# A change to a kernel

A Trainium2 kernel in raw Bass. Each change is traced through the code before it is run; then its result is given, and at the end why.

## The inputs

From the reference program:

~~~python
D_MODEL = 1024
BATCH = 1
SEQ = 128
DEPTH = 1
DEC_BATCH = 1
DEC_SEQ = 2048
PAST_LEN = 128
GRID_W = 64
D_MIX = D_MODEL
D_ATT = D_MIX // 2
D_CONV = D_MIX - D_ATT
HEAD_DIM = 64
V_DIM = 2 * HEAD_DIM
N_ATT_HEADS = D_ATT // V_DIM
CONV_W = 3
ROPE_FREQS = HEAD_DIM // 4
ROPE_BASE = 10000.0
Q_BLOCK = 128
EPS = 1e-6
SPLITS = (D_ATT, D_ATT, D_ATT, D_ATT, D_CONV, D_CONV, D_CONV, D_CONV)
D_IN = sum(SPLITS)
kernel_name = "hymba_diffattn_shortconv_dit_step"
_drawn_inputs = setup_inputs
def setup_inputs(seed: int = 0) -> dict:
    key = jax.random.key(seed)
    ks = jax.random.split(key, 20)
    f = jnp.float32
    nrm = lambda k, s, sc: jax.random.normal(k, s, f) * sc
    return {
        "x_prompt": nrm(ks[0], (BATCH, SEQ, D_MODEL), 1.0),
        "x_sample": nrm(ks[1], (DEC_BATCH, DEC_SEQ, D_MODEL), 1.0),
        "cache_k": nrm(ks[2], (DEC_BATCH, DEPTH, PAST_LEN, N_ATT_HEADS, 2, HEAD_DIM), 1.0),
        "cache_v": nrm(ks[3], (DEC_BATCH, DEPTH, PAST_LEN, N_ATT_HEADS, V_DIM), 1.0),
        "c": nrm(ks[4], (DEC_BATCH, D_MODEL), 1.0),
        "c_ctx": nrm(ks[5], (D_MODEL,), 1.0),
        "norm_w": 1.0 + nrm(ks[6], (DEPTH, D_MODEL), 0.02),
        "w_ada": nrm(ks[7], (DEPTH, D_MODEL, 3 * D_MODEL), 0.5 * D_MODEL ** -0.5),
        "b_ada": nrm(ks[8], (DEPTH, 3 * D_MODEL), 0.02),
        "w_in": nrm(ks[9], (DEPTH, D_MODEL, D_IN), D_MODEL ** -0.5),
        "q_norm_w": 1.0 + nrm(ks[10], (DEPTH, HEAD_DIM), 0.02),
        "k_norm_w": 1.0 + nrm(ks[11], (DEPTH, HEAD_DIM), 0.02),
        "lambda_q1": nrm(ks[12], (DEPTH, HEAD_DIM), 0.1),
        "lambda_k1": nrm(ks[13], (DEPTH, HEAD_DIM), 0.1),
        "lambda_q2": nrm(ks[14], (DEPTH, HEAD_DIM), 0.1),
        "lambda_k2": nrm(ks[15], (DEPTH, HEAD_DIM), 0.1),
        "subln_w": 1.0 + nrm(ks[16], (DEPTH, V_DIM), 0.02),
        "conv_w": nrm(ks[17], (DEPTH, CONV_W, D_CONV), CONV_W ** -0.5),
        "conv_b": nrm(ks[18], (DEPTH, D_CONV), 0.02),
        "w_out": nrm(ks[19], (DEPTH, D_MIX, D_MODEL), D_MIX ** -0.5),
    }
def setup_inputs(seed=0):
    import zlib
    import numpy as np
    out = dict(_drawn_inputs(seed))
    spreads = {}
    factors = {'cache_k': 8.0,
     'cache_v': 8.0,
     'norm_w': 2.843,
     'q_norm_w': 8.0,
     'k_norm_w': 2.739,
     'lambda_q1': 8.0,
     'lambda_k1': 4.597,
     'lambda_q2': 64.0,
     'lambda_k2': 8.0,
     'subln_w': 64.0,
     'conv_b': 26.682}
    for name, (base, spread) in spreads.items():
        noise = np.random.default_rng([zlib.crc32(name.encode()), seed]).standard_normal(out[name].shape)
        drawn = base * np.exp(spread * noise) if base else spread * noise
        out[name] = __import__('jax').numpy.asarray(drawn.astype(out[name].dtype))
    for name, factor in factors.items():
        out[name] = (out[name] * factor).astype(out[name].dtype)
    return out
~~~

## The kernel

This version passes the check below. Parts that the changes do not touch are left out, as marked.

~~~python
import math
from contextlib import ExitStack
import numpy as np
import concourse.bass as bass
from concourse import mybir
F32 = mybir.dt.float32
F32R = mybir.dt.float32r
ALU = mybir.AluOpType
ACT = mybir.ActivationFunctionType
AX = mybir.AxisListType
P = 128
D = 1024
DJ = D // P
SAMPLE, PROMPT, CACHE = 2048, 128, 128
T = SAMPLE + PROMPT
KEYS = SAMPLE + CACHE
KCOLS = KEYS + PROMPT
H = 4
HD = 64
N = 512
NG = -(-T // N)
GW = -(-T // (NG * 64)) * 64
GROUPS = [(g * GW, min(GW, T - g * GW)) for g in range(NG)]
# ... lines 24 to 26 left out
XGROUPS = [(g * XG, XG) for g in range(SAMPLE // XG)] + [(SAMPLE, PROMPT)]
KT = KEYS // P
TILES = T // P
EPS = 1e-6
LAM_INIT = 0.8 - 0.6 * math.exp(-0.3 * 0)
BANKS = 5
# ... lines 33 to 35 left out
QT = SAMPLE // P
NORM_AT = {2: 0, 4: 1, 5: 2, 6: 3}
ITS = H * QT // 4
TGROUPS = [(0, 4), (4, 4), (8, 4), (12, 4), (16, 1)]
PIECES = [(0, 1024), (1024, SAMPLE), (SAMPLE, KEYS)]
S_COMB, S_TR, S_PV, S_OUT = 2, 3, 5, 7
NT = H * QT
def wait(eng, sem, value):
    if isinstance(value, int) and value <= 0:
        return
# ... lines 46 to 52 stand in the diff
    with ctx:
        def sb(name, shape, dt=F32, c=ctx):
            return c.enter_context(nc.sbuf_tensor(name, shape, dt))
        def sem(name):
            return ctx.enter_context(nc.semaphore(name))
        ps = ctx.enter_context(nc.psum_tensor("ps", [P, 8, N], F32))
# ... lines 59 to 65 left out
        sc = sb("sc", [P, DJ, 2])
# ... lines 67 to 90 left out
        with ExitStack() as bctx:
            kb = sb("kb", [P, 2, 2, KEYS], F32R, bctx)
            qb = sb("qb", [P, 4, 2, 2, P], F32R, bctx)
# ... lines 94 to 110 stand in the diff
            sb("pad0", [P, 2 * KEYS - 2 * DJ * P - H * N], F32, cctx)
            wo = sb("wo", [P, DJ, 2, DJ, P], F32R, cctx)
# ... lines 113 to 120 left out
        xs = scr[:, 0:4096].rearrange("p (b j t) -> p b j t", b=2, j=DJ)
        xsq = scr[:, 4096:6144].rearrange("p (j t) -> p j t", j=DJ)
# ... lines 123 to 128 stand in the diff
        sig = scr[:, 0:2 * N].rearrange("p (b n) -> p b n", b=2)
        gs, ccs, cc_, chi, clo = (scr[:, i * N:(i + 1) * N] for i in range(2, 7))
# ... lines 131 to 133 left out
        gcb = scr[:, g0:g0 + T]
        def useq(tg):
            c0, n = GROUPS[tg]
            return [(ub, c0, slice(0, n))] if tg < TG else [(ub, c0, slice(0, SPLIT)), (up, 0, slice(SPLIT, n))]
# ... lines 138 to 143 left out
        s_raw2 = [sem(f"s_raw2{i}") for i in range(2)]
        s_craw = sem("s_craw")
        s_rope = sem("s_rope")
        stored = sem("stored")
        q_stored = [sem(f"q_stored{i}") for i in range(2)]
        aux_stored = sem("aux_stored")
        lam_ch = sem("lam_ch")
        lam_e = sem("lam_e")
# ... lines 152 to 155 left out
        sum_mm = sem("sum_mm")
# ... lines 157 to 164 left out
        z_mm = sem("z_mm")
        z_used = sem("z_used")
        hi_ready = sem("hi_ready")
# ... lines 168 to 174 stand in the diff
        zr_ready = sem("zr_ready")
        sig_ready = sem("sig_ready")
        cvc = sem("cvc")
        tapped = sem("tapped")
        s_p = sem("s_p")
        s_k = sem("s_k")
        s_v = [sem(f"s_v{i}") for i in range(2)]
        s_q = [sem(f"s_q{i}") for i in range(4)]
        pr_mm = sem("pr_mm")
        pr_v = sem("pr_v")
        pr_a = sem("pr_a")
# ... lines 186 to 200 left out
        e0_done = sem("e0_done")
# ... lines 202 to 209 stand in the diff
        c_raw = [sem(f"c_raw{i}") for i in range(2)]
# ... lines 211 to 227 left out
        V_UNITS = TILES
# ... lines 229 to 231 left out
        XN = len(XGROUPS)
# ... lines 233 to 236 left out
        def f32(ap):
            return ap.bitcast(F32)
        def r32(ap):
            return ap.bitcast(F32R)
        def v_tiles(g):
            return range(max(0, 2 * g - 3), 2 * g - 1) if g < XN else range(2 * g - 3, TILES)
        def trbank(g):
            cnt = TGROUPS[g][1]
            return ps[:, 5 + g % 2, 0:cnt * P] if g < 4 else ps[:, 4, 2 * P:(2 + cnt) * P]
        @block.sync
        def _(sp):
# ... lines 248 to 252 left out
            def load_ada(hf):
                wait(sp, mod_mm, hf - 1)
# ... lines 255 to 257 left out
            sp.dma_start(vraw.rearrange("p (h t) -> p h t", h=H),
                         a["cache_k"].rearrange("h p t -> p h t")).then_inc(s_craw, 16)
            load_ada(1)
            sp.dma_start(xs[:, 0], a["xT"][:, :, 0:XG]).then_inc(s_x[0], 16)
            sp.wait_ge(hi_ready, 1)
            sp.wait_ge(lo_ready, 1)
# ... lines 264 to 276 stand in the diff
            load_w(1, 1)
# ... lines 278 to 284 left out
            for g in range(1, XN + 1):
                if g + 1 < XN:
# ... lines 287 to 292 left out
                if g == XN:
                    sp.wait_ge(hlo_ready, XN)
# ... lines 295 to 307 stand in the diff
                    if u == 2:
# ... lines 309 to 314 left out
                    if u == NG - 1:
                        sp.dma_start(a["new_k"][h], qt1[u % 2][:, SPLIT:n]).then_inc(aux_stored, 16)
                    sp.wait_ge(q_lo, QK_UNITS * h + u + 1)
                    dst = spill["k"] if u < NG else spill["q"]
                    for hl, src in ((0, qhi), (1, qlo)):
                        sp.dma_start(dst[h, hl, :, c0:c0 + n], src[u % 2][:, 0:n]).then_inc(q_stored[u % 2], 16)
            def load_q(t, head, col):
                for ver in range(2):
                    for hl in range(2):
                        half = HD * (hl ^ ver)
                        sp.dma_start(f32(qb[half:half + HD, t, ver]),
                                     spill["q"][head, hl, :, col:col + P].rearrange("(m d) t -> d m t", m=2))\
                            .then_inc(s_q[t], 16)
            def load_k(head):
                for hl in range(2):
                    for k0, k1, c0 in ((0, SAMPLE, 0), (SAMPLE, KEYS, T)):
                        sp.dma_start(f32(kb[HD * hl:HD * hl + HD, head % 2, :, k0:k1]),
# ... lines 332 to 339 stand in the diff
                        for ver in range(2):
                            half = HD * (hl ^ ver)
                            sp.dma_start(f32(qp[half:half + HD, ver, 2 * head:2 * head + 2]),
                                         spill["q"][head, hl, :, SAMPLE:T].rearrange("(m d) t -> d m t", m=2))\
                                .then_inc(s_p, 16)
# ... lines 345 to 351 stand in the diff
                for hl, src in ((0, chi), (1, clo)):
                    sp.dma_start(spill["cv"][f, hl, :, c0:c0 + n], src[:, 0:n]).then_inc(stored, 16)
            for f in range(H):
                c = CVC + CV * f
                for tg in range(NG):
# ... lines 357 to 366 left out
                    sp.wait_ge(z_used, CV0 + CV_UNITS * f + CV * tg + 1)
                    sp.dma_start(spill["ga"][f, :, c0:c0 + n], gs[:, 0:n]).then_inc(aux_stored, 16)
                    if tg == TG and f + 1 < H:
                        sp.wait_ge(w_lo, c + 6)
                        load_w(c + 7, 0)
# ... lines 372 to 378 stand in the diff
            load_k(0)
            store_conv(H - 1, TG - 1)
            load_q(1, 0, P)
            load_q(2, 0, 2 * P)
            store_conv(H - 1, TG)
# ... lines 384 to 390 stand in the diff
                wait(sp, c_wlo, n - 1)
                sp.dma_start(worw[:, n % 2], a["w_out"][n]).then_inc(c_raw[n % 2], 16)
            for it in range(ITS):
                head = it // 4
                for t in range(4):
# ... lines 396 to 401 left out
                    if it % 4 == 0 and head > 0 and t == 3:
                        sp.wait_ge(pv_mm, 4 * it - 1)
                        load_v(head, 0)
                    if it % 4 == 1 and head > 0 and t == 0:
                        sp.wait_ge(pv_mm, 4 * (it - 1))
# ... lines 407 to 459 left out
        def _(pool):
# ... lines 461 to 463 left out
            def qk_unit(h, u, unit=True, lo=True):
                k = QK_UNITS * h + u
                b = u % 2
                if unit:
                    n = GROUPS[u % NG][1]
                    t1, t2 = qt1[b][:, 0:n], qt2[b][:, 0:n]
                    cols = slice(GROUPS[u % NG][0], GROUPS[u % NG][0] + n)
# ... lines 471 to 522 left out
        def _(pe):
            def sums(k, n, lhsT, parts, bank):
                pe.wait_ge(sq_ready, k + 1)
                wait(pe, std_ready, k - 1)
                for j, part in enumerate(parts):
                    mm = pe.matmul(ps[:, bank, 0:n], lhsT, part, start=(j == 0), stop=(j == len(parts) - 1))
                mm.then_inc(sum_mm, 1)
            def passes(out, slot_of, rhs_of):
                todo = [(0, 0), (0, 1), (1, 0)]
                for i, (l, r) in enumerate(todo):
                    for j in range(DJ):
                        mm = pe.matmul(out, slot_of(l, j), rhs_of(r, j),
# ... lines 535 to 537 left out
            def mod_turn(hf):
                pe.wait_ge(mod_cp, hf + 1)
                for i in range(4 * hf, 4 * hf + 4):
                    mm = pe.transpose(ps[:, 7, 2 * i:2 * i + 2], modr[0:2, i * P:(i + 1) * P], ident[0:2, 0:2])
                mm.then_inc(mod_tr, 1)
            pe.wait_ge(sc_ready, 1)
            for hf in range(6):
                pe.wait_ge(s_wada[hf % 2], 16 * (hf // 2 + 1))
                wait(pe, mod_cp, hf - 4)
                for j in range(DJ):
                    mm = pe.matmul(ps[0:2, hf % BANKS, :], sc[:, j], wad[:, hf % 2, :, j, :],
# ... lines 549 to 586 left out
            with pe.Fori(0, H) as f:
                for tg in range(NG):
                    c0, n = GROUPS[tg]
                    for s in range(CV):
                        if tg == 0:
                            pe.wait_ge(w_lo, CVC + CV * f + s + 1)
                        pe.wait_ge(z_used, CV0 + CV_UNITS * f + CV * tg + s - 4)
                        passes(ps[:, (CV0 + s) % BANKS, 0:n], lambda l, j: w[:, CV_SLOT[s], l, j, :],
                               lambda r, j: hT[:, r, j, c0:c0 + n])
            def prompt_scores():
                pe.wait_ge(s_p, 16 * (6 * H + 1))
                pe.wait_ge(exp_done, 4 * NT)
                for m in range(2 * H):
                    for ver in range(2):
                        mm = pe.matmul(ps[:, m // 4, (m % 4) * P:(m % 4 + 1) * P], qp[:, ver, m], kp[:, m],
                                       start=(ver == 0), stop=(ver == 1))
                mm.then_inc(pr_mm, 1)
            def prompt_transposes():
                pe.wait_ge(pr_v, 7)
                for h in range(H):
# ... lines 607 to 635 stand in the diff
                for ver in range(2):
                    for c0 in range(k0, k1, N):
# ... lines 638 to 640 left out
                        mm = pe.matmul(out[:, c0 - k0:c1 - k0], qb[:, t, ver, m], keys, start=(ver == 0), stop=(ver == 1))
                return mm
            def step(it, t, sc=True, tr=True, tr_last=True, pv=True):
                n = 4 * it + t
                for p in range(4):
                    if sc:
                        if p == 0:
                            pe.wait_ge(s_q[t], 64 * (it + 1))
                            if t == 0:
                                pe.wait_ge(s_k, 64 * (it // 4 + 1))
                        wait(pe, exp_done, 4 * n + p - 1)
                        pair = ps[:, 2 * (p % 2):2 * (p % 2) + 2, :].rearrange("p c n -> p (c n)")
                        scores(it, t, pair, p // 2, *PIECES[p % 2]).then_inc(s_pair, 1)
                    if p == 0 and tr_last:
                        if sc or n == NT:
                            pe.wait_ge(expc_done, n)
                        transposes(n - 1 - S_TR, (t - 1 - S_TR) % 4, 4)
                    if pv:
# ... lines 659 to 676 stand in the diff
            for it in range(2):
                for t in range(4):
                    n = 4 * it + t
                    step(it, t, tr=n >= S_TR, tr_last=n > S_TR, pv=n >= S_PV)
            with pe.Fori(2, ITS) as it:
                for t in range(4):
                    step(it, t)
            prompt_scores()
            for n in range(NT, NT + S_PV):
# ... lines 686 to 690 left out
            def csums(k, n):
                pe.wait_ge(c_sq, k + 1)
                wait(pe, c_std, k - 1)
                pe.matmul(ps[:, 6 + k % 2, 0:n], ones, csq[:, k % 2, 0:n], start=True, stop=True).then_inc(c_sum, 1)
            def out_half(tg, o, half):
# ... lines 696 to 705 left out
                js = range(H) if half else range(H, DJ)
                for i, (l, r) in enumerate(((0, 0), (0, 1), (1, 0))):
                    for j in js:
                        mm = pe.matmul(ps[:, k % 4, 0:n], wo[:, o, l, j], mix[:, tg % 2, r, j, 0:n],
# ... lines 710 to 724 left out
        def _(act):
            act.wait_ge(s_const, 48)
            act.activation(sc[:].rearrange("p j v -> p (j v)"), c_in, ACT.Silu).then_inc(sc_ready, 1)
            act.wait_ge(lam_ch, 2)
            act.activation(lamt[:, 2:4], lamt[:, 0:2], ACT.Exp).then_inc(lam_e, 1)
            act.wait_ge(s_craw, 16)
            act.activation(r32(vhi), vraw, ACT.Copy).then_inc(hi_ready, 1)
            def w_split(c, buf, slot, ordinal):
                act.wait_ge(s_raw[buf], 16 * ordinal)
# ... lines 734 to 754 stand in the diff
                mod_copy(hf)
            def x_root(g):
                n = XGROUPS[g][1]
                act.wait_ge(sum_mm, g + 1)
                wait(act, rstd_ready, g)
                act.activation(xstd[:, 0:n], ps[:, 5 + g % 2, 0:n], ACT.Sqrt, scale=1.0 / D, bias=eps[:])\
# ... lines 761 to 766 left out
            for c in range(4):
                if c < 2:
                    w_split(c, c, c, 1)
                else:
                    act.wait_ge(s_raw2[c - 2], 16)
                    act.activation(w[:, c, 0], raw2[:, c - 2], ACT.Copy).then_inc(w_hi, 1)
            for g in range(XN):
                c0, n = XGROUPS[g]
                v = 0 if c0 < SAMPLE else 1
                tiles = list(v_tiles(g))
# ... lines 777 to 785 left out
                if 0 < g < XN - 1:
                    x_square(g + 1)
                for t in tiles[-1:]:
                    v_hi(t)
                if g + 1 < XN:
                    x_root(g + 1)
                if g == 1:
# ... lines 793 to 799 stand in the diff
                b = u % 2
                if sq:
                    n = GROUPS[u % NG][1]
                    act.wait_ge(z_mm, QK0 + k + 1)
                    act.wait_ge(sum_mm, XN + k - 1)
                    act.activation(qsq[b][:, 0:n], ps[:, (QK0 + u) % BANKS, 0:n], ACT.Square).then_inc(sq_ready, 1)
                if root:
                    n = GROUPS[(u - 1) % NG][1]
                    act.wait_ge(sum_mm, XN + k)
                    act.wait_ge(z_used, QK0 + k - 2)
                    act.activation(qrs[1 - b][:, 0:n], ps[:, 5 + (XN + u - 1) % 2, 0:n], ACT.Sqrt,
                                   scale=1.0 / HD, bias=eps[:]).then_inc(std_ready, 1)
                if u == 1 and sq:
                    act.wait_ge(z_mm, QK0 + QK_UNITS * h)
                    w_split(QKC + 2 * h + 1, 1, 0, 2 + h)
                if u == 6:
                    act.wait_ge(z_mm, QK0 + QK_UNITS * h + NG)
# ... lines 817 to 832 left out
            def conv(f, last):
# ... lines 834 to 836 left out
                for tg in range(NG):
                    n = GROUPS[tg][1]
                    for s in range(2):
                        act.wait_ge(z_mm, CV0 + CV_UNITS * f + CV * tg + s + 1)
                        act.wait_ge(z_used, CV0 + CV_UNITS * f + CV * (tg - 1) + s + 1)
                        act.activation(sig[:, s, 0:n], ps[:, (CV0 + s) % BANKS, 0:n], ACT.Sigmoid).then_inc(sig_ready, 1)
                if not last:
                    w_split(0, 0, CV_SLOT[0], 9 + 3 * f)
                    act.wait_ge(z_mm, CV0 + CV_UNITS * f + CV_UNITS - 3)
                    w_split(0, 1, CV_SLOT[1], 8 + 2 * f)
            conv(0, False)
            with act.Fori(1, H - 1) as f:
                conv(f, False)
            conv(H - 1, True)
            def prompt_exp():
                act.wait_ge(pr_v, 2)
# ... lines 853 to 859 stand in the diff
                act.wait_ge(pr_a, 3)
                act.dma_start(spill["att"][:, :, SAMPLE:T].rearrange("h p t -> p h t"),
                              pro[:].rearrange("p (h t) -> p h t", h=H)).then_inc(aux_stored, 16)
# ... lines 863 to 875 stand in the diff
                wait(act, att_stored[pb], 16 * (it - (2 if t == 1 else 1)))
                act.activation(atto[:, pb], ps[:, 7, pb * 2 * P:(pb + 1) * 2 * P], ACT.Copy).then_inc(att_evac, 1)
            def att_store(it, t):
# ... lines 879 to 882 left out
                if isinstance(it, int):
                    dst = spill["att"][u // 4, :, q0:q0 + 2 * P]
# ... lines 885 to 887 left out
            def step(it, t, sc=True, tr=True, tr_last=True, out=True):
                n = 4 * it + t
                b = t % 2
                for p in range(4):
                    m, c = p // 2, p % 2
                    if out and p == 0:
                        att_out(it, t)
                    if sc and p == 3:
                        act.wait_ge(mxc_done, n + 1)
                        wait(act, a_ready, 2 * (n - 1))
                        for mc in range(2):
                            dst = e0[:, t] if mc == 0 else e1[:, b]
                            em = act.activation(dst[:, SAMPLE:KEYS], ps[:, 4, mc * P:(mc + 1) * P], ACT.Exp,
                                                bias=stt[:, b, 0, 3 * mc + 2:3 * mc + 3],
                                                accum_out=stt[:, b, 1, 3 * mc + 2:3 * mc + 3])
                        em.then_inc(expc_done, 1)
                    if sc:
                        act.wait_ge(mx_done, 4 * n + p + 1)
                        if p == 0:
                            wait(act, t_mm, 5 * (n - 3))
                        if p == 2:
                            wait(act, a_ready, 2 * (n - 1) - 1)
                        if p == 3:
                            wait(act, a1_ready, n - 1)
                        dst = e0[:, t] if m == 0 else e1[:, b]
                        act.activation(dst[:, c * 1024:(c + 1) * 1024],
                                       ps[:, 2 * c:2 * c + 2, :].rearrange("p c n -> p (c n)"), ACT.Exp,
# ... lines 915 to 925 stand in the diff
            for it in range(3):
                for t in range(4):
                    n = 4 * it + t
                    step(it, t, tr=n >= S_TR, tr_last=n > S_TR, out=n >= S_OUT and t % 2 == 1)
            with act.Fori(3, ITS) as it:
                for t in range(4):
                    step(it, t, out=t % 2 == 1)
            for n in range(NT, NT + S_OUT - 1):
# ... lines 934 to 939 left out
                if n == NT + 2:
                    act.wait_ge(a_ready, 2 * NT)
                    act.wait_ge(a1_ready, NT)
# ... lines 943 to 979 left out
        def _(dve):
# ... lines 981 to 988 left out
            dve.tensor_tensor(lamt[:, 4:5], lamt[:, 3:4], lamt[:, 2:3], ALU.subtract).then_inc(lam_ch, 1)
            dve.wait_ge(lam_ch, 6)
            dve.tensor_scalar(lamc[:, 1:2], lamt[:, 4:5], -LAM_INIT, None, ALU.add).then_inc(lam_ch, 1)
            def cache_lo(i):
# ... lines 993 to 1005 stand in the diff
                wait(dve, xn_ready, g)
                dve.reciprocal(xrstd[:, 0:n], xstd[:, 0:n]).then_inc(rstd_ready, 1)
            dve.wait_ge(s_x[0], 16)
# ... lines 1009 to 1021 stand in the diff
                                      b_ada.rearrange("p (n o) -> p n o", o=1).to_broadcast([P, 24, 2]), ALU.add)\
# ... lines 1023 to 1031 left out
                c0 = XGROUPS[g][0]
                dve.tensor_copy(hT[:, 0, :, c0:c0 + n], x).then_inc(hhi_ready, 1)
# ... lines 1034 to 1051 stand in the diff
                comp = 1 - u // NG
                k = QK_UNITS * h + u
                b = u % 2
                rs, zn = qrs[b][:, 0:n], qzn[b][:, 0:n]
                dve.wait_ge(std_ready, XN + k + 1)
                dve.reciprocal(rs, rs).then_inc(rstd_ready, 1)
                dve.wait_ge(rstd_ready, XN + k + 1)
                wait(dve, p_t1, k)
                wait(dve, sh_ready, k - 1)
                dve.scalar_tensor_tensor(zn, ps[:, (QK0 + u) % BANKS, 0:n], qks[:, comp:comp + 1], rs,
                                         ALU.mult, ALU.mult).then_inc(z_used, 1)
                wait(dve, zr_ready, k)
                dve.wait_ge(z_used, QK0 + k + 1)
# ... lines 1065 to 1082 left out
            def conv_group(f, tg):
# ... lines 1084 to 1088 left out
                for i in range(3):
                    if i:
                        dve.wait_ge(cvc, base + i)
                    for seq, o, cols in useq(tg):
                        u = seq[:, o + i:o + i + cols.stop - cols.start]
                        if i == 0:
                            tap = dve.tensor_scalar(cc_[:, cols], u, wcol(0), wcol(3), ALU.mult, ALU.add)
                        else:
                            tap = dve.scalar_tensor_tensor(cc_[:, cols], u, wcol(i), cc_[:, cols], ALU.mult, ALU.add)
                    tap.then_inc(cvc, 1)
# ... lines 1099 to 1105 stand in the diff
            def conv(f, last):
                dve.wait_ge(cvc, 4 + 6 * NG * f)
# ... lines 1108 to 1110 left out
                for tg in range(NG):
# ... lines 1112 to 1115 left out
                    dve.wait_ge(aux_stored, 16 * (1 + H) + 16 * (NG * f + tg))
                    dve.tensor_tensor(gs[:, 0:n], z[0], sig[:, 0, 0:n], ALU.mult).then_inc(z_used, 1)
                    dve.wait_ge(sig_ready, 2 * (NG * f + tg) + 2)
                    g = gcb[:, c0:c0 + n]
                    dve.tensor_tensor(g, z[1], sig[:, 1, 0:n], ALU.mult).then_inc(z_used, 1)
                    dve.wait_ge(z_mm, z0 + 3)
                    dve.wait_ge(z_used, z0 + 2)
# ... lines 1123 to 1148 left out
            def prompt_maps():
                scores_p = maps(ps[:, 0:2, :].rearrange("p c n -> p (c n)"))
                dve.wait_ge(pr_mm, 1)
                dve.tensor_reduce(stp[:, 0], scores_p, AX.X, ALU.max).then_inc(pr_v, 1)
                dve.wait_ge(pr_v, 1)
                dve.tensor_tensor(maps(ep[:]), scores_p, wide(stp[:, 0]), ALU.subtract).then_inc(pr_v, 1)
                dve.wait_ge(pr_a, 1)
                dve.tensor_reduce(stp[:, 1], maps(ep[:]), AX.X, ALU.add).then_inc(pr_v, 1)
                dve.wait_ge(pr_v, 3)
                dve.reciprocal(stp[:, 2], stp[:, 1]).then_inc(pr_v, 1)
                dve.wait_ge(pr_v, 4)
                dve.tensor_tensor(stp[:, 3].rearrange("p (h m) -> p h m", m=2),
                                  stp[:, 2].rearrange("p (h m) -> p h m", m=2),
                                  lamc[:].rearrange("p (o m) -> p o m", o=1).to_broadcast([P, H, 2]), ALU.mult)\
                    .then_inc(pr_v, 1)
                dve.wait_ge(pr_v, 5)
                dve.tensor_tensor(maps(ep[:]), maps(ep[:]), wide(stp[:, 3]), ALU.mult).then_inc(pr_v, 1)
                dve.wait_ge(pr_v, 6)
# ... lines 1167 to 1185 stand in the diff
                dve.scalar_tensor_tensor(e0[:, t, k0:k1], e0[:, t, k0:k1], stt[:, t % 2, 7, c:c + 1],
                                         e1[:, t % 2, k0:k1], ALU.mult, ALU.add).then_inc(a_ready, 1)
            def bc(x):
# ... lines 1189 to 1195 stand in the diff
                    m, c = p // 2, p % 2
                    if sc:
                        dve.wait_ge(s_pair, 4 * n + p + 1)
                        if p == 0:
                            wait(dve, coef_done, n - 1)
                        dve.tensor_reduce(stt[:, b, 0, 3 * m + c:3 * m + c + 1],
                                          ps[:, 2 * c:2 * c + 2, :].rearrange("p c n -> p (c n)"), AX.X, ALU.max,
                                          negate=True).then_inc(mx_done, 1)
                    if p == 0 and comb:
                        combine(n - S_COMB, (t - S_COMB) % 4, 0)
                    if p == 0 and den:
                        dve.wait_ge(f_done, n)
# ... lines 1208 to 1225 stand in the diff
                        dve.tensor_reduce(stt[:, b, 5, 2:4], stt[:, b, 0, :].rearrange("p (m c) -> p m c", m=2), AX.X,
                                          ALU.min).then_inc(gm_done, 1)
                        dve.wait_ge(gm_done, n + 1)
                        dve.tensor_tensor(three(stt[:, b, 2, :]), bc(stt[:, b, 5, 2:4]), three(stt[:, b, 0, :]),
                                          ALU.subtract).then_inc(d_done, 1)
                    if p == 2 and comb:
                        combine(n - S_COMB, (t - S_COMB) % 4, 2)
                    if sc and p == 2:
                        dve.wait_ge(s_ctx, n + 1)
# ... lines 1235 to 1246 stand in the diff
                    prompt_maps()
                if n == NT + 2:
# ... lines 1249 to 1255 stand in the diff
                n = GROUPS[tg][1]
# ... lines 1257 to 1294 left out
def _rope_tables():
# ... lines 1296 to 1303 left out
    for p in range(P):
        d = p % HD
        half, lower, i = d // 32, d % 32 < 16, d % 16
# ... lines 1307 to 1313 left out
def kernel(**inputs):
# ... lines 1315 to 1317 left out
    def cols(v):
# ... lines 1319 to 1328 left out
    small = np.concatenate([
        cols(x["norm_w"][0]), np.tile(x["q_norm_w"][0], 2)[:, None], np.tile(x["k_norm_w"][0], 2)[:, None],
# ... lines 1331 to 1352 left out
    for name, shape in (("y", [DJ, P, T]), ("new_k", [H, P, PROMPT]), ("new_v", [P, H * P])):
# ... lines 1354 to 1358 left out
    new_v = np.asarray(r["out_new_v"]).reshape(1, 1, PROMPT, H, P)
    return (np.ascontiguousarray(y[SAMPLE:])[None], np.ascontiguousarray(y[:SAMPLE])[None],
            np.ascontiguousarray(new_k), np.ascontiguousarray(new_v))
~~~

## The check

Each version is built for the chip and then run in the instruction-level simulator with its race detector on. The run must end, and the outputs must be finite and agree with the reference within bounds. A version can fail by a data race, a semaphore race, a deadlock, NaN or inf, wrong values, a read of memory that it has not written, or a refusal by the build. The simulator fills memory that was never written with NaN and refuses most reads of bytes that still belong to an earlier tile. The race detector takes semaphore waits and drains, with what follows from them, as order. Queue order serves between TensorE's matmuls and transposes, except in the row-tile case below; on another engine it does not order a compute instruction's write after an earlier compute instruction's read, whatever the distance. It also counts as data races, when nothing orders them, two engines on one PSUM bank and 32-partition quadrant, reads included; two matmuls from different row tiles of one tiling mode into one bank and quadrant; and two Pool instructions in which different Q7 cores both read or both write the same 16 partitions, the cores being counted from each operand's start partition. A wait on an engine's compute instruction covers its earlier compute instructions. Most reads of SBUF or PSUM bytes last written under another tensor's name are refused, padding included.

## Change 1, to the kernel above

~~~diff
--- before.py
+++ after.py
@@ -46,7 +46,7 @@
     eng.wait_ge(sem, value)
 def hymba_layer(nc, a):
     spill = {}
-    for name, shape in (("k", [H, 2, P, KCOLS]), ("q", [H, 2, P, T]), ("v", [H, P, KT + 1, 2, P]),
+    for name, shape in (("k", [H, 2, P, KCOLS]), ("q", [H, 2, P, T]), ("v", [H, P, TILES, P]),
                         ("ga", [H, P, T]), ("cv", [H, 2, P, T]), ("att", [H, P, T])):
         spill[name] = nc.dram_tensor(f"spill_{name}", shape, F32, kind="Internal").ap()
     ctx = ExitStack()
@@ -94,17 +94,19 @@
             e1 = sb("e1", [P, 2, KEYS], F32, bctx)
             e0 = sb("e0", [P, 4, KEYS], F32, bctx)
             stt = sb("stt", [P, 2, 8, 6], F32, bctx)
-            vb = sb("vb", [P, KT, 2, P], F32R, bctx)
-            at = sb("at", [P, 2, 2, KT, 2 * P], F32R, bctx)
+            vb = sb("vb", [P, KT, P], F32, bctx)
+            sb("vpad", [P, KT, P], F32, bctx)
+            at = sb("at", [P, 2, 2, KT, 2 * P], F32, bctx)
             atto = sb("atto", [P, 2, 2 * P], F32, bctx)
             stp = sb("stp", [P, 4, 2 * H], F32, bctx)
             qp = sb("qp", [P, 2, 2 * H, P], F32R, bctx)
             kp = sb("kp", [P, 2 * H, P], F32R, bctx)
-            vp = sb("vp", [P, H, 2, P], F32R, bctx)
+            vp = sb("vp", [P, H, P], F32, bctx)
             ep = sb("ep", [P, 2 * H * P], F32, bctx)
             ap_ = sb("ap", [P, H * P], F32, bctx)
-            atp = sb("atp", [P, 2, H, P], F32R, bctx)
+            atp = sb("atp", [P, H, P], F32, bctx)
             pro = sb("pro", [P, H * P], F32, bctx)
+            sb("ppad", [P, 2 * H * P], F32, bctx)
         with ExitStack() as cctx:
             worw = sb("worw", [P, 2, DJ, P], F32, cctx)
             atr = sb("atr", [P, H, N], F32, cctx)
@@ -123,6 +125,8 @@
         xstd, xrstd = scr[:, 6144:6400], scr[:, 6400:6656]
         vraw = scr[:, 4352:4864]
         vhi, vlo = scr[:, 6656:7168], scr[:, 7168:7680]
+        vout = [vhi, vlo]
+        V_STORED = 32 + 16 * TILES
         cosT, sinT = scr[:, 0:T], scr[:, T:2 * T]
         qsq, qhi, qlo = ([scr[:, 2 * T + (2 * i + b) * N:2 * T + (2 * i + b + 1) * N] for b in range(2)] for i in range(3))
         qrs, qzn, qt1, qt2 = ([qx[:, 2 * i + b] for b in range(2)] for i in range(4))
@@ -168,7 +172,6 @@
         lo_ready = sem("lo_ready")
         q_hi = sem("q_hi")
         q_lo = sem("q_lo")
-        nv_ready = sem("nv_ready")
         sh_ready = sem("sh_ready")
         p_t1 = sem("p_t1")
         p_t2 = sem("p_t2")
@@ -202,8 +205,8 @@
         a_ready = sem("a_ready")
         a1_ready = sem("a1_ready")
         t_mm = sem("t_mm")
-        t_hi = sem("t_hi")
-        t_lo = sem("t_lo")
+        t_act = sem("t_act")
+        t_dve = sem("t_dve")
         pv_mm = sem("pv_mm")
         att_evac = sem("att_evac")
         att_stored = [sem(f"att_stored{i}") for i in range(2)]
@@ -264,13 +267,7 @@
             for hl, src in ((0, vhi), (1, vlo)):
                 sp.dma_start(spill["k"][:, hl, :, T:KCOLS].rearrange("h p t -> p h t"),
                              src.rearrange("p (h t) -> p h t", h=H)).then_inc(stored, 16)
-            sp.dma_start(vraw, a["cache_v"]).then_inc(s_craw, 16)
             load_ada(2)
-            sp.wait_ge(hi_ready, 2)
-            sp.wait_ge(lo_ready, 2)
-            for hl, src in ((0, vhi), (1, vlo)):
-                sp.dma_start(spill["v"][:, :, KT - 1, hl, :].rearrange("h p e -> p h e"),
-                             src.rearrange("p (h e) -> p h e", h=H)).then_inc(stored, 16)
             load_ada(3)
             sp.dma_start(xs[:, 1], a["xT"][:, :, XG:2 * XG]).then_inc(s_x[1], 16)
             load_w(0, 0)
@@ -295,13 +292,10 @@
                     sp.wait_ge(sum_mm, XN)
                     sp.dma_start(scr[:, 0:2 * T], a["rope"]).then_inc(s_rope, 16)
                 for t in v_tiles(g):
-                    sp.wait_ge(hi_ready, 2 + t + 1)
                     sp.wait_ge(z_used, t + 1)
-                    for hl, src in ((0, vhi), (1, vlo)):
-                        sp.dma_start(spill["v"][:, :, t if t < TILES - 1 else KT, hl, :].rearrange("h p e -> p h e"),
-                                     src.rearrange("p (h e) -> p h e", h=H)).then_inc(stored, 16)
-            sp.wait_ge(nv_ready, 1)
-            sp.dma_start(a["new_v"], vraw).then_inc(aux_stored, 16)
+                    sp.dma_start(spill["v"][:, :, t, :].rearrange("h p e -> p h e"),
+                                 vout[t % 2].rearrange("p (h e) -> p h e", h=H)).then_inc(stored, 16)
+            sp.dma_start(a["new_v"], vout[(TILES - 1) % 2]).then_inc(aux_stored, 16)
             for h in range(H):
                 for u in range(QK_UNITS):
                     c0, n = GROUPS[u % NG]
@@ -332,8 +326,10 @@
                                      spill["k"][head, hl, :, c0:c0 + k1 - k0].rearrange("(m d) t -> d m t", m=2))\
                             .then_inc(s_k, 16)
             def load_v(head, part):
-                j0, j1 = (0, 9) if part == 0 else (9, KT)
-                sp.dma_start(f32(vb[:, j0:j1]), spill["v"][head, :, j0:j1]).then_inc(s_v[part], 16)
+                j0, j1 = (0, 9) if part == 0 else (9, KT - 1)
+                sp.dma_start(vb[:, j0:j1], spill["v"][head, :, j0:j1]).then_inc(s_v[part], 16)
+                if part == 1:
+                    sp.dma_start(vb[:, KT - 1], a["cache_v"][:, head * P:(head + 1) * P]).then_inc(s_v[part], 16)
             def load_prompt():
                 for head in range(H):
                     for hl in range(2):
@@ -345,7 +341,7 @@
                         sp.dma_start(f32(kp[HD * hl:HD * hl + HD, 2 * head:2 * head + 2]),
                                      spill["k"][head, hl, :, SAMPLE:T].rearrange("(m d) t -> d m t", m=2))\
                             .then_inc(s_p, 16)
-                sp.dma_start(f32(vp[:]), spill["v"][:, :, KT].rearrange("h p l e -> p h l e")).then_inc(s_p, 16)
+                sp.dma_start(vp[:], spill["v"][:, :, TILES - 1].rearrange("h p e -> p h e")).then_inc(s_p, 16)
             def store_conv(f, tc):
                 c0, n = GROUPS[tc]
                 sp.wait_ge(cvc, 4 + 6 * (NG * f + tc) + 6)
@@ -372,7 +368,7 @@
                     for tc in ([] if tg == 0 else [tg - 1] if tg < TG else [TG - 1, TG] if f < H - 1 else []):
                         store_conv(f, tc)
             sp.wait_ge(z_mm, ALL)
-            sp.wait_ge(stored, 32 * (2 + V_UNITS))
+            sp.wait_ge(stored, V_STORED)
             for i in range(2):
                 sp.wait_ge(q_stored[i], 32 * H * QK_UNITS // 2)
             load_q(0, 0, 0)
@@ -384,7 +380,7 @@
             load_q(3, 0, 3 * P)
             load_v(0, 0)
             load_v(0, 1)
-            sp.wait_ge(stored, 32 * (2 + V_UNITS + H * NG))
+            sp.wait_ge(stored, V_STORED + 32 * H * NG)
             sp.wait_ge(aux_stored, 16 * (1 + H + H * NG))
             load_prompt()
             def load_wo(n):
@@ -607,29 +603,28 @@
                     mm = pe.transpose(ps[:, 2, h * P:(h + 1) * P], ap_[:, h * P:(h + 1) * P], ident)
                 mm.then_inc(pr_mm, 1)
             def prompt_product():
-                pe.wait_ge(pr_v, 8)
+                pe.wait_ge(pr_a, 2)
                 for h in range(H):
-                    for i, (l, r) in enumerate(((0, 0), (0, 1), (1, 0))):
-                        mm = pe.matmul(ps[:, 3, h * P:(h + 1) * P], vp[:, h, l], atp[:, r, h],
-                                       start=(i == 0), stop=(i == 2))
+                    mm = pe.matmul(ps[:, 3, h * P:(h + 1) * P], vp[:, h], atp[:, h], start=True, stop=True)
                 mm.then_inc(pr_mm, 1)
             def transposes(n, t, g):
                 j0, cnt = TGROUPS[g]
                 if g == 0:
                     pe.wait_ge(a_ready, 2 * (n + 1))
                     pe.wait_ge(a1_ready, n + 1)
-                wait(pe, t_lo, 5 * n + g - 1 if g in (2, 3) else 5 * n if g == 4 else 5 * (n - 1) + g + 3)
+                if g == 1:
+                    wait(pe, t_dve, n)
+                else:
+                    wait(pe, t_act, {0: 4 * n - 1, 2: 4 * n + 1, 3: 4 * n + 2, 4: 4 * n}[g])
                 for i in range(cnt):
                     mm = pe.transpose(trbank(g)[:, i * P:(i + 1) * P], e0[:, t, (j0 + i) * P:(j0 + i + 1) * P], ident)
                 mm.then_inc(t_mm, 1)
             def product(b, half, part):
                 js = (range(0, 9), range(9, KT))[half]
-                todo = [(j, l, r) for j in js for l, r in ((0, 0), (0, 1), (1, 0))]
-                cut = [0] + [len(todo) * i // 5 for i in (0, 1, 3, 5)] if half == 0 else [len(todo) * i // 4 for i in range(5)]
+                cut = (0, 0, 1, 5, 9) if half == 0 else (0, 2, 4, 6, 8)
                 for i in range(cut[part], cut[part + 1]):
-                    j, l, r = todo[i]
-                    mm = pe.matmul(ps[:, 7, b * 2 * P:(b + 1) * 2 * P], vb[:, j, l], at[:, b, r, j, :],
-                                   start=(half == 0 and i == 0), stop=(half == 1 and i == len(todo) - 1))
+                    mm = pe.matmul(ps[:, 7, b * 2 * P:(b + 1) * 2 * P], vb[:, js[i]], at[:, b, 0, js[i], :],
+                                   start=(half == 0 and i == 0), stop=(half == 1 and i == len(js) - 1))
                 if part == 3:
                     mm.then_inc(pv_mm, 1)
             def scores(it, t, out, m, k0, k1):
@@ -659,18 +654,19 @@
                         half = 1 - t % 2
                         b = 0 if t in (1, 2) else 1
                         if p == 1 - half:
-                            pe.wait_ge(s_v[half], 16 * ((it + (2 if t == 0 else 3)) // 4))
+                            pe.wait_ge(s_v[half], (32 if half else 16) * ((it + (2 if t == 0 else 3)) // 4))
                             if half == 0:
-                                pe.wait_ge(t_lo, 5 * (n - 4) + 3)
+                                pe.wait_ge(t_act, 4 * (n - 4) + 3)
                                 wait(pe, att_evac, 2 * it - (2 if t == 1 else 1))
                             else:
-                                pe.wait_ge(t_lo, 5 * (n - 4))
+                                pe.wait_ge(t_act, 4 * (n - 4))
+                                pe.wait_ge(t_dve, n - 4)
                         product(b, half, p)
                     if tr:
                         transposes(n - S_TR, (t - S_TR) % 4, p)
                     if sc and p == 1:
                         wait(pe, expc_done, n)
-                        wait(pe, t_lo, 5 * (n - S_TR))
+                        wait(pe, t_act, 4 * (n - S_TR))
                         scores(it, t, ps[:, 4, 0:P], 0, SAMPLE, KEYS)
                         scores(it, t, ps[:, 4, P:2 * P], 1, SAMPLE, KEYS).then_inc(s_ctx, 1)
             pe.wait_ge(z_used, ALL)
@@ -734,21 +730,18 @@
                 act.activation(w[:, slot, 0], raw[:, buf], ACT.Copy).then_inc(w_hi, 1)
             def v_hi(t):
                 act.wait_ge(z_mm, t + 1)
-                act.wait_ge(stored, 32 * (2 + t))
-                act.activation(r32(vhi), ps[:, t % BANKS, :], ACT.Copy).then_inc(hi_ready, 1)
+                act.wait_ge(stored, 32 + 16 * max(0, t - 1))
+                act.activation(vout[t % 2], ps[:, t % BANKS, :], ACT.Copy).then_inc(z_used, 1)
             def x_square(g):
                 n = XGROUPS[g][1]
                 act.wait_ge(s_x[g % 2], 16 * (g // 2 + 1))
                 wait(act, sum_mm, g)
                 if g == 0:
-                    act.wait_ge(lo_ready, 2)
+                    act.wait_ge(lo_ready, 1)
                 act.activation(xsq[:, :, 0:n], xs[:, g % 2, :, 0:n], ACT.Square).then_inc(sq_ready, 1)
             def mod_copy(hf):
                 act.wait_ge(mod_mm, hf + 1)
                 act.activation(modr[0:2, hf * N:(hf + 1) * N], ps[0:2, hf % BANKS, :], ACT.Copy).then_inc(mod_cp, 1)
-            act.wait_ge(s_craw, 32)
-            act.wait_ge(stored, 32)
-            act.activation(r32(vhi), vraw, ACT.Copy).then_inc(hi_ready, 1)
             mod_copy(0)
             x_square(0)
             for hf in range(1, 4):
@@ -793,7 +786,7 @@
                     w_split(4, 0, 4, 2)
             for t in v_tiles(XN):
                 v_hi(t)
-            act.wait_ge(stored, 32 * (2 + V_UNITS))
+            act.wait_ge(stored, V_STORED)
             act.wait_ge(aux_stored, 16)
             def qk_unit(h, u, sq=True, root=True, hi=True):
                 k = QK_UNITS * h + u
@@ -853,7 +846,7 @@
                 act.activation(ep[:], ep[:], ACT.Exp).then_inc(pr_a, 1)
             def prompt_hi():
                 act.wait_ge(pr_mm, 2)
-                act.activation(atp[:, 0].rearrange("p h t -> p (h t)"), ps[:, 2, :], ACT.Copy).then_inc(pr_a, 1)
+                act.activation(atp[:].rearrange("p h t -> p (h t)"), ps[:, 2, :], ACT.Copy).then_inc(pr_a, 1)
             def prompt_out():
                 act.wait_ge(pr_mm, 3)
                 act.activation(pro[:], ps[:, 3, :], ACT.Copy).then_inc(pr_a, 1)
@@ -863,13 +856,13 @@
             def wo_hi(n):
                 act.wait_ge(c_raw[n % 2], 16 * (n // 2 + 1))
                 act.activation(wo[:, n, 0], worw[:, n % 2], ACT.Copy).then_inc(c_whi, 1)
-            def tr_hi(n, t, g):
+            def tr_act(n, t, g):
                 j0, cnt = TGROUPS[g]
                 act.wait_ge(t_mm, 5 * n + g + 1)
                 if g == 0 and t % 2 == 0:
                     wait(act, pv_mm, n - 2)
                 act.activation(at[:, t // 2, 0, j0:j0 + cnt, (t % 2) * P:(t % 2 + 1) * P],
-                               trbank(g).rearrange("p (j q) -> p j q", j=cnt), ACT.Copy).then_inc(t_hi, 1)
+                               trbank(g).rearrange("p (j q) -> p j q", j=cnt), ACT.Copy).then_inc(t_act, 1)
             def att_out(it, t):
                 pb = 1 if t == 1 else 0
                 act.wait_ge(pv_mm, 4 * it + t - S_PV)
@@ -915,11 +908,11 @@
                                        bias=stt[:, b, 0, 3 * m + c:3 * m + c + 1],
                                        accum_out=stt[:, b, 1, 3 * m + c:3 * m + c + 1]).then_inc(exp_done, 1)
                     if p == 0 and tr_last:
-                        tr_hi(n - 1 - S_TR, (t - 1 - S_TR) % 4, 4)
+                        tr_act(n - 1 - S_TR, (t - 1 - S_TR) % 4, 4)
                     if out and p == 0:
                         att_store(it, t)
-                    if tr:
-                        tr_hi(n - S_TR, (t - S_TR) % 4, p)
+                    if tr and p < 3:
+                        tr_act(n - S_TR, (t - S_TR) % 4, p)
                 if sc:
                     act.wait_ge(d_done, n + 1)
                     act.activation(stt[:, b, 3, :], stt[:, b, 2, :], ACT.Exp).then_inc(f_done, 1)
@@ -993,13 +986,9 @@
                 dve.wait_ge(hi_ready, i + 1)
                 dve.tensor_tensor(r32(vlo), vraw, vhi, ALU.subtract).then_inc(lo_ready, 1)
             cache_lo(0)
-            cache_lo(1)
             def w_split(c, buf, slot, src=raw):
                 dve.wait_ge(w_hi, c + 1)
                 dve.tensor_tensor(w[:, slot, 1], src[:, buf], f32(w[:, slot, 0]), ALU.subtract).then_inc(w_lo, 1)
-            def v_lo(t):
-                dve.wait_ge(hi_ready, 2 + t + 1)
-                dve.tensor_tensor(r32(vlo), ps[:, t % BANKS, :], vhi, ALU.subtract).then_inc(z_used, 1)
             def x_recip(g):
                 n = XGROUPS[g][1]
                 dve.wait_ge(std_ready, g + 1)
@@ -1009,13 +998,10 @@
             x_recip(0)
             for g in range(XN):
                 n = XGROUPS[g][1]
-                tiles = list(v_tiles(g))
                 dve.wait_ge(rstd_ready, g + 1)
                 x = xs[:, g % 2, :, 0:n]
                 dve.tensor_tensor(x, x, xrstd[:, 0:n].rearrange("p (o t) -> p o t", o=1).to_broadcast([P, DJ, n]),
                                   ALU.mult).then_inc(xn_ready, 1)
-                for t in tiles[:-1]:
-                    v_lo(t)
                 if g == 0:
                     dve.wait_ge(mod_tr, 6)
                     dve.tensor_tensor(mod[:], ps[:, 7, 0:48].rearrange("p (n v) -> p n v", v=2),
@@ -1034,18 +1020,10 @@
                 dve.wait_ge(hhi_ready, g + 1)
                 dve.tensor_tensor(hT[:, 1, :, c0:c0 + n], x, f32(hT[:, 0, :, c0:c0 + n]), ALU.subtract)\
                     .then_inc(hlo_ready, 1)
-                for t in tiles[-1:]:
-                    v_lo(t)
                 if g + 1 < XN:
                     x_recip(g + 1)
                 if g == 1:
                     w_split(4, 0, 4)
-            v_lo(TILES - 2)
-            dve.wait_ge(z_mm, TILES)
-            dve.wait_ge(hi_ready, 2 + TILES)
-            dve.wait_ge(sum_mm, XN)
-            dve.tensor_copy(vraw, ps[:, (TILES - 1) % BANKS, :]).then_inc(nv_ready, 1)
-            v_lo(TILES - 1)
             dve.wait_ge(lam_ch, 7)
             def qk_unit(h, u):
                 n = GROUPS[u % NG][1]
@@ -1099,7 +1077,7 @@
                 dve.wait_ge(cvc, base + 3)
                 dve.tensor_tensor(cc_[:, 0:n], cc_[:, 0:n], gcb[:, c0:c0 + n], ALU.mult).then_inc(cvc, 1)
                 dve.wait_ge(cvc, base + 4)
-                dve.wait_ge(stored, 32 * (2 + V_UNITS) + 32 * (NG * f + tg))
+                dve.wait_ge(stored, V_STORED + 32 * (NG * f + tg))
                 dve.tensor_copy(r32(chi[:, 0:n]), cc_[:, 0:n]).then_inc(cvc, 1)
                 dve.wait_ge(cvc, base + 5)
                 dve.tensor_tensor(r32(clo[:, 0:n]), cc_[:, 0:n], chi[:, 0:n], ALU.subtract).then_inc(cvc, 1)
@@ -1167,19 +1145,16 @@
                 eh = ep[:].rearrange("p (h m t) -> p h m t", h=H, m=2)
                 dve.tensor_tensor(ap_[:].rearrange("p (h t) -> p h t", h=H), eh[:, :, 0], eh[:, :, 1], ALU.add)\
                     .then_inc(pr_v, 1)
-            def prompt_lo():
-                dve.wait_ge(pr_a, 2)
-                dve.tensor_tensor(atp[:, 1].rearrange("p h t -> p (h t)"), ps[:, 2, :],
-                                  f32(atp[:, 0]).rearrange("p h t -> p (h t)"), ALU.subtract).then_inc(pr_v, 1)
             def wo_lo(n):
                 dve.wait_ge(c_whi, n + 1)
                 dve.tensor_tensor(wo[:, n, 1], worw[:, n % 2], f32(wo[:, n, 0]), ALU.subtract).then_inc(c_wlo, 1)
-            def tr_lo(n, t, g):
-                j0, cnt = TGROUPS[g]
-                dve.wait_ge(t_hi, 5 * n + g + 1)
-                cols = slice((t % 2) * P, (t % 2 + 1) * P)
-                dve.tensor_tensor(at[:, t // 2, 1, j0:j0 + cnt, cols], trbank(g).rearrange("p (j q) -> p j q", j=cnt),
-                                  f32(at[:, t // 2, 0, j0:j0 + cnt, cols]), ALU.subtract).then_inc(t_lo, 1)
+            def tr_dve(n, t):
+                j0, cnt = TGROUPS[3]
+                dve.wait_ge(t_mm, 5 * n + 4)
+                if t % 2 == 0:
+                    wait(dve, pv_mm, n - 2)
+                dve.tensor_copy(at[:, t // 2, 0, j0:j0 + cnt, (t % 2) * P:(t % 2 + 1) * P],
+                                trbank(3).rearrange("p (j q) -> p j q", j=cnt)).then_inc(t_dve, 1)
             def combine(n, t, c):
                 k0, k1 = PIECES[c]
                 dve.wait_ge(e1_done, 3 * n + (1 if c == 0 else 2))
@@ -1189,7 +1164,7 @@
                 return x.rearrange("p (m o) -> p m o", o=1).to_broadcast([P, 2, 3])
             def three(x):
                 return x.rearrange("p (m c) -> p m c", m=2)
-            def step(it, t, sc=True, den=True, comb=True, tr=True, tr_last=True):
+            def step(it, t, sc=True, den=True, comb=True, tr_last=True):
                 n = 4 * it + t
                 b = t % 2
                 for p in range(4):
@@ -1208,18 +1183,14 @@
                         dve.tensor_tensor(stt[:, 1 - b, 4, :], stt[:, 1 - b, 3, :], stt[:, 1 - b, 1, :], ALU.mult)\
                             .then_inc(fz_done, 1)
                     if p == 0 and tr_last:
-                        tr_lo(n - 1 - S_TR, (t - 1 - S_TR) % 4, 3)
+                        tr_dve(n - 1 - S_TR, (t - 1 - S_TR) % 4)
                     if p == 0 and den:
                         dve.wait_ge(fz_done, n)
                         dve.tensor_reduce(stt[:, 1 - b, 5, 0:2], three(stt[:, 1 - b, 4, :]), AX.X, ALU.add)\
                             .then_inc(den_done, 1)
-                    if p == 0 and tr_last:
-                        tr_lo(n - 1 - S_TR, (t - 1 - S_TR) % 4, 4)
                     if p == 0 and den:
                         dve.wait_ge(den_done, n)
                         dve.reciprocal(stt[:, 1 - b, 6, 0:2], stt[:, 1 - b, 5, 0:2]).then_inc(rden_done, 1)
-                    if p > 0 and tr:
-                        tr_lo(n - S_TR, (t - S_TR) % 4, p - 1)
                     if p == 3 and sc:
                         dve.wait_ge(mxc_done, n + 1)
                         dve.wait_ge(mx_done, 4 * n + 4)
@@ -1235,12 +1206,12 @@
                         dve.tensor_reduce(stt[:, b, 0, 2:6:3], ps[:, 4, 0:2 * P].rearrange("p (m k) -> p m k", m=2), AX.X,
                                           ALU.max, negate=True).then_inc(mxc_done, 1)
             for t in range(4):
-                step(0, t, den=t >= 1, comb=t >= S_COMB, tr=t >= S_TR, tr_last=t > S_TR)
+                step(0, t, den=t >= 1, comb=t >= S_COMB, tr_last=t > S_TR)
             with dve.Fori(1, ITS) as it:
                 for t in range(4):
                     step(it, t)
             for n in range(NT, NT + S_TR + 1):
-                step(n // 4, n % 4, sc=False, den=n == NT, comb=n < NT + S_COMB, tr=n < NT + S_TR)
+                step(n // 4, n % 4, sc=False, den=n == NT, comb=n < NT + S_COMB, tr_last=n <= NT + S_TR)
                 if n == NT:
                     wo_lo(0)
                     wo_lo(1)
@@ -1249,7 +1220,6 @@
                     wo_lo(2)
                     wo_lo(3)
                 if n == NT + 3:
-                    prompt_lo()
                     for o in range(4, DJ):
                         wo_lo(o)
             def norm(tg, h):
~~~

### Trace

1. The diff, in order.
 - `spill["v"]` becomes `[H, P, TILES, P]`, with no hi/lo axis.
 - `vb`, `vp`, `atp` and `at` become F32. The first three lose their hi/lo axis, and `vpad` and `ppad` are added.
 - `vout = [vhi, vlo]` and `V_STORED = 32 + 16 * TILES` are new. `nv_ready` goes, and `t_hi`/`t_lo` become `t_act`/`t_dve`.
 - SP: the cache_v staging goes. Each V tile gets one store from `vout[t % 2]`, and new_v is stored from `vout`. `load_v` part 1 is now two DMAs on `s_v[1]`, and the `stored` totals change.
 - PE: `prompt_product`, `transposes`, `product` and the waits in `step`.
 - ACT: `v_hi` writes `vout[t % 2]` and increments `z_used`. `tr_act` covers g 0, 1, 2, 4, and `x_square` waits for `lo_ready` 1.
 - DVE: `v_lo`, the new_v copy, `prompt_lo` and `tr_lo` go. `tr_dve` copies g 3.

2. Space. `vb` gives up KT·P words and `vpad` takes KT·P. `vp` and `atp` give up 512 words each and `ppad` takes 2·4·128 = 1024. The total is unchanged, and the two pads are never read.

3. Transpose banks. `trbank` gives g0 bank 5, g1 bank 6, g2 bank 5, g3 bank 6, g4 bank 4. ACT raises `t_act` four times per n: g0 4n+1, g1 4n+2, g2 4n+3, g4 4n+4. DVE raises `t_dve` to n+1 for g3.
 - g0 waits 4n-1, which is g2 of n-1, the last user of bank 5.
 - g1 waits `t_dve` n, which is g3 of n-1.
 - g2 waits 4n+1 (g0) and g3 waits 4n+2 (g1).
 - g4 waits 4n, and `expc_done` n covers the context exp in bank 4.
 - The context scores wait `t_act` 4(n-3), which is g4 of n-4.

 Each bank is evacuated before its next write, so no two engines meet there.

4. `at` against `product`. At step 5 (t=1, half 0, b=0) the tiles are 0..8, from groups 0 to 2 of n=0 and n=1. The wait 4·1+3 = 7 is g2 of n=1. At step 6 (half 1) the waits are `t_act` 8 and `t_dve` 2, so all of n=1 is written. The cuts (0,0,1,5,9) and (0,2,4,6,8) cover 9 and 8 tiles. Part 0 of half 0 issues nothing and its wait stands at p=1, while `start` and `stop` fall on the first and last matmul. For overwriting, n=4 waits `pv_mm` 2 on both writers, which is pair (0,1) finished in steps 5 and 6. This closes.

5. Can DVE's `tr_dve` deadlock PE? PE step n, p=1, waits for `tr_dve(n-4)`, which DVE issues in its step n at p=0. That needs `s_pair` 4n+1 (PE, p=0, earlier), `t_mm` 5(n-4)+4 (PE step n-1) and `pv_mm` n-6 (PE step n-2). All lie earlier in PE's order. One oddity is that in `dve.Fori(1, ITS)`, at it=1 and t=0, the value is 4·1-4-2 = -2. A loop expression is not an int, so the early return in `wait` need not catch it. As a signed comparison it is already met. The printed lines do not settle how such a value is treated, so no verdict rests on it.

6. `z_used` now has ACT as writer for 17 tiles and DVE afterwards. DVE's first qk increment follows `dve.wait_ge(std_ready, XN + k + 1)`, an ACT root issued after every `v_hi`. A wait on an ACT instruction covers the earlier ones, so the two groups of increments are ordered.

7. `x_square(0)` overwrites `scr[4096:6144]`, which contains `vraw` (4352:4864). `lo_ready` 1 comes from `cache_lo(0)`, the last reader of `vraw`, which itself waited for ACT's read. The cache_v load into `vraw` is gone, so nothing else sits there. This closes.

8. `load_v` part 1 puts two DMAs on `s_v[1]`, and the wait is 32 per head, the sum of everything issued to that point. `load_v` reads tiles 0..15 of the spill and takes tile 16 from `a["cache_v"]`. `vp` takes tile TILES-1 = 16, the prompt tile. The indices agree.

9. The V staging ring. ACT runs `act.wait_ge(stored, 32 + 16 * max(0, t - 1))` and then writes `vout[t % 2]`. SP runs `sp.wait_ge(z_used, t + 1)`, then a store from `vout[t % 2]` that ends `.then_inc(stored, 16)`.
 - t=0: wait 32, both cache-key stores landed; `vhi` is written and store 0 issues.
 - t=1: wait 32 again, already met; `vlo` is written and store 1 issues. Nothing makes store 1 wait for store 0.
 - t=2: wait 48, after which `vhi`, the source of store 0, is overwritten.

 Does 48 mean that store 0 has landed? Stores 0 and 1 can both be in flight, and each adds 16 to the one semaphore `stored`. Counted on `stored` alone, the value 48 is reached by 16 from store 0, by 16 from store 1, or by a mixture.

10. Can the shared SP queue order them? The Trainium skill's page on DMA says that completion is not FIFO per issuing engine. It also warns that two DMAs in flight on one semaphore can let a wait pass before the earlier one has fully landed, and asks for one semaphore per in-flight slot. So queue order gives nothing between the increments of these two stores. A look for another wait on `stored` between them: SP has none, and ACT's wait for t=1 is still 32. The removed wait was `32 * (2 + t)`, the full sum of all stores issued, which could not be ambiguous. The new one leaves one store outstanding by design.

11. A middle trip: t=9 waits 32+128 = 160, meaning stores 0..7, while store 8 may be in flight; its increments can stand in for those of store 7. The last, t=16, waits 272 with store 15 possibly outstanding. So the ambiguity likely recurs on every trip from t=2. Other two-deep rings shown, `q_stored[u % 2]`, `s_x[g % 2]`, `c_raw[n % 2]` and `att_stored[pb]`, have a semaphore per slot; `stored` does not. The later waits on `V_STORED` = 304 are full sums and are sound.

12. The remaining changes close: `prompt_product` waits `pr_a` 2, which `prompt_hi` raises after writing `atp`. new_v reads `vout[0]`, tile 16, after `z_used` 17, and ACT waits for `aux_stored` 16.

13. Weighing. Steps 3 to 8 and 12 close, and the negative wait of step 5 is only a doubt. The fault is in steps 9 to 11: over the V tiles a wait on `stored` can be met by the increments of either of two unordered DMAs. A possible overwrite of `vout` under a running store is its consequence. The lack of order is in the program itself, so it does not hang on a lucky schedule, and it comes early, before any attention work. The forecast is a semaphore race on `stored`.

Verdict before the run: it fails with a semaphore race (chance of passing: 8 in 100).

### Result

The version failed with a semaphore race.

~~~text
SemaphoreRace: Activation (I-5472) waits for semaphore $113 stored >= 64, which can be met by SP (I-87) (incremented it to 64) and also by SP (I-89) (incremented it to 80): on hardware the wait may pass after either.
~~~

## Trying a fix

Steps 9 to 11 found it: the message's `stored >= 64` is `v_hi`'s wait at t=3, and I-87 and I-89 on SP are two V stores, reaching 64 and 80. A repair needs one semaphore per slot of `vout`, with both full sums awaited before the later uses.

~~~diff
--- before.py
+++ after.py
@@ -127,5 +127,6 @@
         vhi, vlo = scr[:, 6656:7168], scr[:, 7168:7680]
         vout = [vhi, vlo]
-        V_STORED = 32 + 16 * TILES
+        V_STORED = 32
+        vst = [sem(f"vst{i}") for i in range(2)]
         cosT, sinT = scr[:, 0:T], scr[:, T:2 * T]
         qsq, qhi, qlo = ([scr[:, 2 * T + (2 * i + b) * N:2 * T + (2 * i + b + 1) * N] for b in range(2)] for i in range(3))
@@ -295,5 +296,5 @@
                     sp.wait_ge(z_used, t + 1)
                     sp.dma_start(spill["v"][:, :, t, :].rearrange("h p e -> p h e"),
-                                 vout[t % 2].rearrange("p (h e) -> p h e", h=H)).then_inc(stored, 16)
+                                 vout[t % 2].rearrange("p (h e) -> p h e", h=H)).then_inc(vst[t % 2], 16)
             sp.dma_start(a["new_v"], vout[(TILES - 1) % 2]).then_inc(aux_stored, 16)
             for h in range(H):
@@ -370,4 +371,6 @@
             sp.wait_ge(z_mm, ALL)
             sp.wait_ge(stored, V_STORED)
+            for i in range(2):
+                sp.wait_ge(vst[i], 16 * ((TILES + 1 - i) // 2))
             for i in range(2):
                 sp.wait_ge(q_stored[i], 32 * H * QK_UNITS // 2)
@@ -731,5 +734,6 @@
             def v_hi(t):
                 act.wait_ge(z_mm, t + 1)
-                act.wait_ge(stored, 32 + 16 * max(0, t - 1))
+                act.wait_ge(stored, V_STORED)
+                wait(act, vst[t % 2], 16 * (t // 2))
                 act.activation(vout[t % 2], ps[:, t % BANKS, :], ACT.Copy).then_inc(z_used, 1)
             def x_square(g):
@@ -788,4 +792,6 @@
                 v_hi(t)
             act.wait_ge(stored, V_STORED)
+            for i in range(2):
+                act.wait_ge(vst[i], 16 * ((TILES + 1 - i) // 2))
             act.wait_ge(aux_stored, 16)
             def qk_unit(h, u, sq=True, root=True, hi=True):
~~~

Each wait on a slot now counts every store issued from it, and the next store there follows that wait through `z_used`. The finals are 144 and 128 for nine and eight stores; `stored` keeps 32 for the cache keys plus the conv stores. New risks are two more semaphores and a left-out wait on an old total. The negative `pv_mm` value in the DVE loop, hidden until now, is the larger doubt. Chance of passing: 77 in 100.

The patched version stopped with an error in the simulator.

~~~text
ValueError: sem-ge-reg wait on semaphore #179 (pv_mm) compares with register DVE_tmp_8061 = -2, which the hardware reads as unsigned 4294967294. A wait value must be between 0 and 2147483647.
~~~

### A second try, on top of the first

The run shows the race on `stored` gone and another fault that it hid. DVE's wait on `pv_mm`, semaphore #179, compares with a register of -2, read as unsigned 4294967294. In `dve.Fori(1, ITS)` at it=1, t=0, `step` calls `tr_dve(n - 1 - S_TR, ...)` with 4 - 1 - 3 = 0, so `wait(dve, pv_mm, n - 2)` gets -2 as a loop expression, which the early return in `wait` does not catch. Change 1 brought this wait into the DVE loop; step 5 left it as a doubt. A repair can make the value a plain integer on that trip while keeping the wait that guards `at`. Unrolling it=1 does so. From it=2 the value starts at 4 - 2 = 2. PE starts its loop at 2 and ACT at 3, where the changed waits stay positive.

~~~diff
--- before.py
+++ after.py
@@ -1212,7 +1212,9 @@
                         dve.tensor_reduce(stt[:, b, 0, 2:6:3], ps[:, 4, 0:2 * P].rearrange("p (m k) -> p m k", m=2), AX.X,
                                           ALU.max, negate=True).then_inc(mxc_done, 1)
-            for t in range(4):
-                step(0, t, den=t >= 1, comb=t >= S_COMB, tr_last=t > S_TR)
-            with dve.Fori(1, ITS) as it:
+            for it in range(2):
+                for t in range(4):
+                    n = 4 * it + t
+                    step(it, t, den=n >= 1, comb=n >= S_COMB, tr_last=n > S_TR)
+            with dve.Fori(2, ITS) as it:
                 for t in range(4):
                     step(it, t)
~~~

For it=1 the pair waits become -2 and 0 as integers and are dropped, which is right because `at` has no earlier content to protect. The flags for n=4 to 7 all come out true, as the loop had them, so instructions and counts are the same. The risk left is a later fault in the attention or prompt part that no run has reached, or a left-out line that depends on the loop's start. Steps 3, 4 and 12 argue against the first. Chance of passing: 85 in 100.

The patched version passed the check.

The run confirms both patches together; it was not run on a chip. Each cures its fault: the slots of `vout` no longer share a count, and no DVE loop wait gets a negative value. The two-slot staging is kept whole, and the price is two semaphores and four more DVE steps written out before the loop. The new waits on `stored` in `v_hi` are redundant after t=0. `V_STORED` now counts the cache-key stores alone, despite its name.

## Why change 1 failed

The first rule comes from the message and from the Trainium skill's DMA page: a wait that leaves a DMA out of its count is unsafe when that DMA's increments can stand in for those that the wait counted; they cannot if they are ordered after the wait, or after the increments that the wait counted. Here the left-out store was ordered after neither, and a semaphore per in-flight slot removes the ambiguity. The old wait, `32 * (2 + t)`, counted every store issued so far, so it had one meaning.

The second rule comes from the simulator's error: the hardware reads a register wait value as unsigned, so a loop expression must not go negative. The early return in `wait` protects plain integers only. Before the change, `tr_lo` had no wait on `pv_mm`; it waited for `t_hi` with `5 * n + g + 1`, which is positive from n=0.

A chip would be exposed: the skill page records stale data after two DMAs shared one semaphore, and here ACT could overwrite `vout[t % 2]` while its store still reads it.

The trace in hindsight. The forecast was right, and by the real cause. Steps 9 and 10 decided it. Recounted: t=2 waits 48, t=3 waits 64, t=9 waits 160, t=16 waits 272, `V_STORED` was 304; all agree. The message names the wait at t=3, not the one at t=2 where step 9 first places the ambiguity; step 11's "every trip from t=2" is too wide.

Step 11 is wrong in one wording: SP's wait on `V_STORED` after the conv loop is not a full sum, because conv stores on `stored` have been issued by then. It is sound all the same, because each conv store follows, through `cvc`, a DVE wait for at least `V_STORED`.

Step 5 found the value -2 at it=1 and t=0 but left it as a doubt. The first try's run settled it as a second fault: its remark that the value "is already met" as a signed comparison does not help, since the comparison is unsigned. Step 13's "only a doubt" was therefore too mild.

To carry over. When a staging buffer goes from one slot to two, check whether the wait still counts every DMA issued on its semaphore; if one is left out and is ordered neither after the wait nor after the increments that it counted, give each slot its own semaphore or order that DMA. When a wait's value is a loop expression, work out its lowest value, here on the first trip: a negative one is not skipped as a plain integer is.
